# A change to a kernel

A Trainium2 kernel in raw Bass. Each change is traced through the code before it is run; then its result is given, and at the end why.

## The inputs

From the reference program:

~~~python
D_MODEL = 1024
BATCH = 1
SEQ = 512
DEPTH = 2
CHUNK = 64
N_A_LAYERS = DEPTH // 2
N_B_LAYERS = DEPTH - N_A_LAYERS
A_HEADS = 8
A_HEAD_K = 128
A_HEAD_V = 128
A_QK_WIDTH = A_HEADS * A_HEAD_K
A_V_WIDTH = A_HEADS * A_HEAD_V
A_CONV = 4
A_CONV_WIDTH = 2 * A_QK_WIDTH + A_V_WIDTH
A_IN_WIDTH = 2 * A_QK_WIDTH + 2 * A_V_WIDTH + 2 * A_HEADS
B_HEADS = 16
B_HEAD_DIM = 64
B_WIDTH = B_HEADS * B_HEAD_DIM
LEFT_CHUNKS = 8
BAND = (LEFT_CHUNKS + 1) * CHUNK
REL_CLIP = 256
FFN_DIM = 2816
FFN_CONV = 3
EPS = 1e-6
NEG_INF = -1e30
DEPTH_2 = 1
N_HEADS_SB = 8
HEAD_DIM_SB = 64
D_SB = N_HEADS_SB * HEAD_DIM_SB
N_GROUPS_SGU = 8
GROUP_DIM_SGU = 64
D_SGU = N_GROUPS_SGU * GROUP_DIM_SGU
SGU_CHUNK = 128
Q_BLOCK = 128
IN_WIDTHS = (D_SB, D_SB, D_SB, D_SB, D_SGU, D_SGU, D_SGU, D_MODEL, D_MODEL)
D_IN = 4 * D_SB + 3 * D_SGU + 2 * D_MODEL
_drawn_inputs = setup_inputs
def setup_inputs(seed=0):
    out = dict(first_inputs(seed))
    for name, value in second_inputs(seed + 1).items():
        if name != "x":
            out[name + "_2"] = value
    return out
def setup_inputs(seed=0):
    import zlib
    import numpy as np
    out = dict(_drawn_inputs(seed))
    spreads = {}
    factors = {'a_out_norm': 4.032,
     'kv_norm': 8.0,
     'b_norm': 8.0,
     'b_rel_bias': 5.647,
     'f_norm': 2.693,
     'f_conv_b': 5.509,
     'sgu_ln_g_2': 3.434,
     'sgu_ln_b_2': 3.077,
     'b_spatial_2': 2.938}
    for name, (base, spread) in spreads.items():
        noise = np.random.default_rng([zlib.crc32(name.encode()), seed]).standard_normal(out[name].shape)
        drawn = base * np.exp(spread * noise) if base else spread * noise
        out[name] = __import__('jax').numpy.asarray(drawn.astype(out[name].dtype))
    for name, factor in factors.items():
        out[name] = (out[name] * factor).astype(out[name].dtype)
    return out
~~~

## The kernel

This version passes the check below. Parts that the changes do not touch are left out, as marked.

~~~python
from contextlib import ExitStack
import concourse.bass as bass
from concourse import mybir
F32 = mybir.dt.float32
F32R = mybir.dt.float32r
ALU = mybir.AluOpType
ACT = mybir.ActivationFunctionType
AX_X = mybir.AxisListType.X
P = 128
S = 512
D = 1024
KD = D // P
NC = S // P
HA = 8
F = 2816
KF = F // P
KH = KF // 2
PAIRS = 8
SBP = 4
GPP = 4
EPS = 1e-6
NEG = -1e30
EXT = S - 1 + P
TRI = 10 * P
SEG = [6 * P, 3 * P, P, 0]
LEVELS = [2, 4, 8, 16, 32, 64]
C_ID, C_ONE, C_CUM, C_SUF, C_M1, C_INCL2, C_NEGD, C_LEV = 0, 1, 2, 3, 4, 5, 7, 8
NCONST = C_LEV + len(LEVELS)
G_A, G_KV, G_B, G_F, G_FIN, G_2, G_FIN2 = 0, 8, 16, 24, 40, 48, 56
V_ACONV = 64
V_FCONV = V_ACONV + 96
V_FBIAS = V_FCONV + 264
V_AOUT = V_FBIAS + 88
NVEC = V_AOUT + 1
FROM_ONE_DVE = ("biased", "gy_ready", "mg_lo_ready", "mg_ready", "mixed_read", "ob_lo_ready", "sk_o_ready")
FROM_ONE_ACT = ("at_o_read", "mg_hi_ready", "o_ln", "probT_ready")
class Stage:
    def __init__(self, n, bodies, kc, slots, first, landed, src):
        self.n, self.bodies, self.kc, self.slots = n, bodies, kc, slots
        self.first, self.landed, self.src = first, landed, src
        self.follow = None
    def number(self, i, j):
        return i * self.n + (self.first + j)
# ... lines 44 to 59 left out
ORDER = ["delta", "a_out", "up0", "down0", "attn", "b_out", "up1", "down1", "stick_z", "stick", "sgu", "merge", "out"]
def build(nc, xT, w8, w11, w_gates, consts, vecs, a_log, dt_bias, rel_flip, ln_gb, w_spat, b_spat, outT,
# ... lines 62 to 65 left out
    with ctx:
        top = [16512]
        LIMIT = 229344
        def sb(name, shape, dt=F32, at=None):
            size = 4
            for d in shape[1:]:
                size *= d
            size = (size + 31) // 32 * 32
            where = top[0] if at is None else at
            assert where + size <= LIMIT, (name, where + size - LIMIT)
            if at is None:
                top[0] = where + size
            return nc.alloc_sbuf_tensor_at(name, list(shape), dt, offset=where)
        class Region:
            def __init__(self, start):
                self.at = start
            def sb(self, name, shape, dt=F32):
                size = 4
                for d in shape[1:]:
                    size *= d
                t = sb(name, shape, dt, at=self.at)
                self.at += (size + 31) // 32 * 32
                return t
        made = {}
        def ev(name):
            if name not in made:
                made[name] = ctx.enter_context(nc.semaphore(name))
            return made[name]
# ... lines 94 to 205 left out
        acc = ctx.enter_context(nc.psum_tensor("acc", [P, 3, S], F32))
        pa = ctx.enter_context(nc.psum_tensor("pa", [P, 2, S], F32))
        pb = ctx.enter_context(nc.psum_tensor("pb", [P, S], F32))
        pc = ctx.enter_context(nc.psum_tensor("pc", [P, S], F32))
        pd = ctx.enter_context(nc.psum_tensor("pd", [P, S], F32))
        ext_dram = nc.dram_tensor("ext_dram", [2 * PAIRS, EXT], F32, kind="Internal").ap()
        bias_dram = nc.dram_tensor("bias_dram", [2 * PAIRS, P, S], F32, kind="Internal").ap()
        row_dram = nc.dram_tensor("row_dram", [2, HA * NC, P], F32, kind="Internal").ap()
# ... lines 214 to 218 left out
        acc_done, acc_free = ev("acc_done"), ev("acc_free")
        def raw(s, j):
            return wraw[:, j * KH * P:(j * KH + s.kc) * P]
        def split(s, j, part):
            room = 2 * KH if s.slots == 2 else 2 * KD
            at = (j % s.slots) * room + part * s.kc
            return wsplit[:, at * P:(at + s.kc) * P]
        for name, after in zip(stages, stages[1:]):
            if st[name].slots == st[after].slots:
                st[name].follow = st[after]
        def normed(k):
            return tmp[:, k % 4, :] if k % 4 < 2 else tmp_more[:, k % 4 - 2, :]
        def chunks(ap):
            return ap.rearrange("p (t q) -> p t q", t=NC)
        def over_chunks(ap):
            return ap.unsqueeze(1).to_broadcast([P, NC, P])
        def each(eng, count, body):
            if count > 1:
                with eng.Fori(0, count - 1) as i:
                    body(i, False)
            body(count - 1, True)
        def each_ahead(eng, count, body):
            with eng.Fori(0, count - 2) as i:
                body(i, 2)
            body(count - 2, 1)
            body(count - 1, 0)
# ... lines 245 to 255 left out
            def load(s, i, j):
                dram = w8 if s.kc == KD else w11
                sp.dma_start(raw(s, j), dram[i * s.n + (s.src + j), :, :]).then_inc(raw_landed[j], 16)
# ... lines 259 to 302 left out
            def load_rows(i):
                pool.dma_start(crow[:], row_src[0, i, :].partition_broadcast(P)).then_inc(ev("crow_landed"), 16)
                pool.dma_start(brow[:], row_src[1, i, :].partition_broadcast(P)).then_inc(ev("brow_landed"), 16)
# ... lines 306 to 313 left out
                def load_bias(i):
                    pool.dma_start(bias[:], bias_dram.rearrange("(i e) p x -> i p e x", e=2)[i, :, :, :]
                                   ).then_inc(ev("bias_landed"), 16)
# ... lines 317 to 331 left out
                def weights_of(i):
                    nc.gpsimd.tensor_copy(wcur[:], wsp[:].rearrange("p (i e) t -> p i e t", e=2)[:, i, :, :]
                                          ).then_inc(ev("wcur_ready"), 1)
# ... lines 335 to 339 left out
        def _(pe):
            mm = nc.tensor.matmul
            turn = nc.tensor.transpose
            def product(s, j, out, a, b, k0, k1, x_at=0, first=0, last=None):
                last = s.kc - 1 if last is None else last
                whi = split(s, j, 0).rearrange("p (k n) -> p k n", k=s.kc)
                wlo = split(s, j, 1).rearrange("p (k n) -> p k n", k=s.kc)
                for k in range(k0, k1):
                    mm(out, whi[:, k, :], a[:, x_at + k, :], start=(k == first), stop=False)
                    mm(out, whi[:, k, :], b[:, x_at + k, :], start=False, stop=False)
                    m = mm(out, wlo[:, k, :], a[:, x_at + k, :], start=False, stop=(k == last))
                return m
            def tile(s, i, j, a=xhi, b=xlo, k0=0, k1=KD):
                if k0 == 0:
                    pe.wait_ge(w_lo_ready, s.number(i, j) + 1)
                    if s.first >= 32 or not isinstance(i, int) or s.number(i, j) >= s.slots:
                        pe.wait_ge(acc_free, s.number(i, j) + 1 - s.slots)
                m = product(s, j, acc[:, j % s.slots, :], a, b, k0, k1)
                if k1 == KD:
                    m.then_inc(acc_done, 1)
            def norm(n):
                pe.wait_ge(ev("ssq_added"), KD * (n + 1))
                mm(pd[:], ones, ssq[:], start=True, stop=True).then_inc(ev("norm_sum"), 1)
            def opening(s, m, i=0, js=(0, 1), a=xhi, b=xlo):
                lag = 3
                for k in range(KD + (lag if len(js) > 1 else 0)):
                    if k < KD:
                        pe.wait_ge(ev("x_lo_ready"), KD * m + k + 1)
                        tile(s, i, js[0], a, b, k0=k, k1=k + 1)
                    if len(js) > 1 and k >= lag:
                        tile(s, i, js[1], a, b, k0=k - lag, k1=k - lag + 1)
            pe.wait_ge(ev("consts_landed"), 32)
# ... lines 372 to 395 left out
            NL = len(LEVELS)
            def qk_norms(i):
                pe.wait_ge(ev("qk_squared"), i + 1)
                mm(pa[:, 0, :], ones, sq[:, 0, :], start=True, stop=True)
                mm(pa[:, 1, :], ones, sq[:, 1, :], start=True, stop=True).then_inc(ev("qk_sums"), 1)
            def out_pieces(o, hi, lo, ready, count, done, upto):
                if done == 0:
                    pe.wait_ge(acc_free, o.first)
                    pe.wait_ge(ready, count)
                for c in range(done, upto):
                    j, k = c // (KD - 1), c % (KD - 1)
                    tile(o, 0, j, hi, lo, k0=k, k1=k + 1)
            def delta(i, last):
# ... lines 409 to 430 left out
                for n in range(NL):
# ... lines 432 to 447 left out
                    m.then_inc(ev("join_done"), 1)
                    if not last and n in (0, 1, 2, 3):
                        tile(s, i, 2 + (n + 1) // 3, k0=[2, 5, 0, 3][n], k1=[3, 6, 1, 4][n])
                pe.wait_ge(ev("tt_ready"), (i + 1) * (NL + 1))
# ... lines 452 to 477 left out
            def residual(name, a, b):
                s = st[name]
                pe.wait_ge(acc_free, s.first)
                for j in range(s.n):
                    tile(s, 0, j, a, b, k0=KD - 1 if name in ("a_out", "b_out") and j < 2 else 0)
                with pe.Fori(1, s.bodies) as i:
                    for j in range(s.n):
                        tile(s, i, j, a, b)
# ... lines 486 to 506 left out
            def pieces(s, i, done, upto, last_x=(xhi, xlo)):
                while done < upto:
                    j, k0 = done // KD, done % KD
                    k1 = min(KD, k0 + upto - done)
                    tile(s, i, j, *(last_x if j == 2 else (xhi, xlo)), k0=k0, k1=k1)
                    done += k1 - k0
            def attention():
# ... lines 514 to 517 left out
                ahead = [0, 2, 4, 7, 9, 11, 14, 16, 19, 22, 24, 24]
                def body(i, more):
                    pe.wait_ge(acc_free, s.number(i, 1) + 1)
                    pe.wait_ge(ev("probT_ready"), i * 8 + 1)
                    for t in range(NC):
                        m = turn(pb[:, t * P:t * P + P], at_v[:, t * P:t * P + P], ident)
                    m.then_inc(ev("at_v_turned"), 1)
                    pe.wait_ge(acc_free, s.number(i, 2) + 1)
                    pe.wait_ge(ev("at_o_read"), i + 1)
                    for step in range(8 + 3):
                        if step < 8:
                            u, e, b = step, step // 4, step % 4
                            c = slice(64 * e, 64 * e + 64)
                            pe.wait_ge(ev("biased"), (i * 8 + u - 1 if u >= 2 else i * 8) + 1)
                            mm(pa[:, u % 2, 0:(b + 1) * P], at_q[c, b * P:b * P + P], at_k[c, 0:(b + 1) * P],
                               start=True, stop=True).then_inc(ev("scores_done"), 1)
                        if more:
                            pieces(s, i + 1, ahead[step], ahead[step + 1], (xq_hi, xq_lo))
                        else:
                            out_pieces(st["b_out"], ob_hi, ob_lo, ev("ob_lo_ready"), PAIRS, [0, 1, 2, 4, 5, 6, 8, 9, 11, 12, 13][step],
                                       [1, 2, 4, 5, 6, 8, 9, 11, 12, 13, 14][step])
                        if 2 <= step < 10:
                            u, b = step - 2, (step - 2) % 4
                            pe.wait_ge(ev("prob_ready"), i * 8 + (u + 1))
                            if u >= 2:
                                pe.wait_ge(ev("probT_ready"), i * 8 + (u - 1) + 1)
                            else:
                                pe.wait_ge(ev("at_vt_ready"), i + 1)
                            for k in range(b + 1):
                                m = turn([pb, pc][u % 2][:, k * P:k * P + P], prob[:, u % 4, k * P:k * P + P], ident)
                            m.then_inc(ev("prob_turned"), 1)
                        if step >= 3:
                            u, e, b = step - 3, (step - 3) // 4, (step - 3) % 4
                            pe.wait_ge(ev("probT_ready"), i * 8 + (u + 1) + 1)
                            for k in range(b + 1):
                                m = mm(pd[64 * e:64 * e + 64, b * P:b * P + P], at_vt[:, k, 64 * e:64 * e + 64],
                                       probT[:, u % 2, k * P:k * P + P], start=(k == 0), stop=(k == b))
                            m.then_inc(ev("pv_done"), 1)
                each_ahead(pe, PAIRS, body)
            def stick():
                s = st["stick"]
                pe.wait_ge(acc_free, s.first)
                pieces(s, 0, 0, 3 * KD)
                ahead = [0, 2, 5, 8, 11, 13, 15, 17, 19, 20, 20]
                def fill(i, more, done, upto):
                    if more:
                        pieces(s, i + 1, done, upto)
                    else:
                        pieces(st["sgu"], 0, done, upto)
                def outputs(i, e):
                    pe.wait_ge(ev("sw_ready"), i * 8 + (4 * e + 4))
                    for k in range(NC):
                        m = mm(pd[64 * e:64 * e + 64, k * P:S], sk_vt[:, k, 64 * e:64 * e + 64],
                               sw[:, e, SEG[k]:SEG[k] + (4 - k) * P], start=(k == 0), stop=(k == 3))
                    return m
                def body(i, more):
                    pe.wait_ge(acc_free, s.number(i, 2) + 1)
                    for t in range(NC):
                        m = turn(pb[:, t * P:t * P + P], sk_v[:, t * P:t * P + P], ident)
                    m.then_inc(ev("sk_v_turned"), 1)
                    pe.wait_ge(ev("sk_o_ready"), i + 1)
                    for step in range(8 + 2):
                        if step < 8:
                            u, e, k = step, step // 4, 3 - step % 4
                            c = slice(64 * e, 64 * e + 64)
                            if u >= 2:
                                pe.wait_ge(ev("zs_ready"), i * 8 + (u - 1))
                            mm(pa[:, u % 2, 0:(4 - k) * P], sk_k[c, k * P:k * P + P], sk_q[c, k * P:S],
                               start=True, stop=True).then_inc(ev("logits_done"), 1)
                        fill(i, more, ahead[step], ahead[step + 1])
                        if step >= 2:
                            u, e, k = step - 2, (step - 2) // 4, 3 - (step - 2) % 4
                            out = [pb, pc][u % 2]
                            pe.wait_ge(ev("sp_ready"), i * 8 + (u + 1))
                            if u >= 2:
                                pe.wait_ge(ev("drest"), i * 8 + (u - 1))
                            else:
                                pe.wait_ge(ev("sk_vt_ready"), i + 1)
                            for kk in range(k, NC):
                                lhs = cst[:, C_SUF, :] if kk == k else ones
                                m = mm(out[:, (kk - k) * P:(4 - k) * P], lhs, sp[:, e, SEG[kk]:SEG[kk] + (4 - kk) * P],
                                       start=(kk == k), stop=(kk == 3))
                            m.then_inc(ev("suffix_done"), 1)
                        if step == 8:
                            outputs(i, 0)
                    fill(i, more, 20, 24)
                    outputs(i, 1).then_inc(ev("sk_o_done"), 1)
                each_ahead(pe, SBP, body)
            def gating():
                s = st["sgu"]
                pe.wait_ge(acc_free, s.first)
                def body(i, last):
                    pe.wait_ge(acc_free, s.number(i, 0) + 1)
                    for t in range(NC):
                        m = turn(pb[:, t * P:t * P + P], gv[:, t * P:t * P + P], ident)
                    m.then_inc(ev("gv_turned"), 1)
                    if last:
                        tile(st["merge"], 0, 0)
                        tile(st["merge"], 0, 1)
                    else:
                        pieces(s, i + 1, 0, 2 * KD)
                    pe.wait_ge(ev("vn_spatial_ready"), i + 1)
                    pe.wait_ge(ev("wcur_ready"), i + 1)
                    pe.wait_ge(ev("mixed_read"), i + 1)
                    for e in range(2):
                        for t in range(NC):
                            m = mm(pc[64 * e:64 * e + 64, t * P:t * P + P], xc[:, 2 * t + e, :], wcur[:, e, :],
                                   start=True, stop=True)
                    m.then_inc(ev("mixed"), 1)
                    if not last:
                        pieces(s, i + 1, 2 * KD, 3 * KD)
                each(pe, GPP, body)
            def merge():
                s = st["merge"]
                pe.wait_ge(acc_free, s.first)
                def both_up(i):
                    pe.wait_ge(w_lo_ready, s.number(i, 2) + 1)
                    pe.wait_ge(acc_free, s.number(i, 2) - 2)
                    product(s, 2, acc[:, 2, :], ya_hi, ya_lo, 0, 4, last=3)
                    product(s, 2, pa[:, 0, :], yb_hi, yb_lo, 4, 8, x_at=-4, first=4).then_inc(acc_done, 1)
# ... lines 638 to 682 left out
        def _(act):
            A = nc.scalar.activation
            tables = nc.scalar.preload_act_table_set
            def cast(s, i, j):
                act.wait_ge(raw_landed[j], i * 16 + 16 * (s.landed[j] + 1))
                A(split(s, j, 0), raw(s, j), ACT.Copy).then_inc(w_hi_ready, 1)
            def cast_ahead(s, i, j, last):
                act.wait_ge(acc_done, s.number(i, j) + 1)
                if j + s.slots < s.n:
                    cast(s, i, j + s.slots)
                elif not last:
                    cast(s, i + 1, j + s.slots - s.n)
                elif s.follow:
                    cast(s.follow, 0, j + s.slots - s.n)
            def open_stage(name, js=None):
                s = st[name]
                act.wait_ge(acc_done, s.first)
                for j in js or range(s.slots):
                    cast(s, 0, j)
            def cast_x(m, hi):
                for k in range(KD):
                    act.wait_ge(ev("xn_ready"), KD * m + k + 1)
                    A(hi[:, k, :], normed(k), ACT.Copy).then_inc(ev("x_hi_ready"), 1)
            def root(n):
                act.wait_ge(ev("norm_sum"), n + 1)
                A(rstd[:], pd[:], ACT.Ln, bias=eps_d, scale=1.0 / D).then_inc(ev("norm_ln"), 1)
                act.wait_ge(ev("norm_ln"), n + 1)
                A(rstd[:], rstd[:], ACT.Exp, scale=-0.5).then_inc(ev("rstd_ready"), 1)
# ... lines 711 to 738 left out
            def conv_newest(j, head):
                w = vec[:, V_ACONV + 32 * (j - 1):V_ACONV + 32 * j].rearrange("p (h t) -> p h t", t=4)
                A(ys[:, j - 1, :], acc[:, j % 2, :], ACT.Copy, scale=w[:, head, 3:4]).then_inc(ev("conv_newest"), 1)
            def silu(i, j):
                act.wait_ge(acc_free, s.number(i, j) + 1)
                A(ys[:, j - 1, :], ys[:, j - 1, :], ACT.Silu).then_inc(ev("qkv_silu"), 1)
            def square_qk(i):
                act.wait_ge(ev("qkv_silu"), i * 3 + 5)
                A(sq[:, 0, :], ys[:, 0, :], ACT.Square)
                A(sq[:, 1, :], ys[:, 1, :], ACT.Square).then_inc(ev("qk_squared"), 1)
# ... lines 749 to 765 left out
            def qk_norms(i):
                act.wait_ge(ev("qk_sums"), i + 1)
                A(rqk[:], pa[:], ACT.Ln, bias=eps_d).then_inc(ev("rqk_ln"), 1)
                act.wait_ge(ev("rqk_ln"), i + 1)
                A(rqk[:], rqk[:], ACT.Exp, scale=-0.5).then_inc(ev("rqk_ready"), 1)
            def decay(i):
                act.wait_ge(ev("dec_exponent"), i + 1)
                A(dec[:], dec[:], ACT.Exp).then_inc(ev("dec_ready"), 1)
            def delta(i, last, last_qkv=False):
# ... lines 775 to 778 left out
                else:
                    cast_ahead(s, i, 0, False)
                A(ys[:, 3, :], acc[:, 0, :], ACT.Copy).then_inc(acc_free, 1)
                act.wait_ge(ev("k_turned"), i + 1)
# ... lines 783 to 789 left out
                if not last:
                    cast_ahead(s, i, 1, False)
                    conv_newest(1, i + 1)
                    cast_ahead(s, i, 2, False)
                    conv_newest(2, i + 1)
                    tables("silu_and_others")
# ... lines 796 to 834 left out
                delta(i, False)
            delta(HA - 2, False, True)
            delta(HA - 1, True)
            def residual(name, n):
                s = st[name]
                per = s.n // (2 if s.kc == KH else 1)
                tables("natural_log_exp_and_others")
                def body(i, last):
                    for j in range(s.n):
                        end = last and j == s.n - 1
                        if not end:
                            cast_ahead(s, i, j, last)
                        if s.kc == KD or j % 2:
                            m = j if s.kc == KD else j // 2
                            act.wait_ge(acc_free, s.number(i, j) + 1)
                            A(tmp[:, m % 2, :], h[:, i * per + m, :], ACT.Square).then_inc(ev("h_squared"), 1)
                        if end:
                            cast_ahead(s, i, j, last)
                each(act, s.bodies, body)
            def ffn(layer, n):
                s = st[f"up{layer}"]
                w = vec[:, V_FCONV + 132 * layer:V_FCONV + 132 * layer + 132].rearrange("p (g f t) -> p g f t", g=2, t=3)
                wb = vec[:, V_FBIAS + 44 * layer:V_FBIAS + 44 * layer + 44].rearrange("p (g f a) -> p g f a", g=2, a=1)
                tables("silu_and_others")
                def body(i, last):
                    for j in range(4):
                        f, g = i * 2 + j // 2, j % 2
                        cast_ahead(s, i, j, last)
                        A(fy[:, j, :], acc[:, j % 2, :], ACT.Identity, scale=w[:, g, f, 2:3], bias=wb[:, g, f, :]
                          ).then_inc(ev("ffn_newest"), 1)
                        if g == 1:
                            act.wait_ge(acc_free, s.number(i, j - 1) + 1)
                            A(fy[:, j - 1, :], fy[:, j - 1, :], ACT.Silu).then_inc(ev("gate_silu"), 1)
                            act.wait_ge(ev("hid_ready"), f + (KF * layer + 1))
                            A(hid_hi[:, f, :], fy[:, j, :], ACT.Copy).then_inc(ev("hid_hi_ready"), 1)
                each(act, s.bodies, body)
                residual(f"down{layer}", n)
            def attention():
                s = st["attn"]
                for j in range(3):
                    cast_ahead(s, 0, j, False)
                def copy_kv(i):
                    act.wait_ge(acc_done, s.number(i, 1) + 1)
                    A(at_k[:], acc[:, 0, :], ACT.Copy).then_inc(acc_free, 1)
                    A(at_v[:], acc[:, 1, :], ACT.Copy).then_inc(acc_free, 1)
                def copy_q(i):
                    act.wait_ge(acc_done, s.number(i, 2) + 1)
                    A(at_q[:], acc[:, 2, :], ACT.Copy, scale=0.125).then_inc(acc_free, 1)
                copy_kv(0)
                copy_q(0)
                def body(i, more):
                    act.wait_ge(ev("at_v_turned"), i + 1)
                    A(at_vt[:].rearrange("p t q -> p (t q)"), pb[:], ACT.Copy).then_inc(ev("at_vt_ready"), 1)
                    for step in range(8 + 2):
                        if not more and step == 0:
                            open_stage("b_out")
                        if more and step in (4, 8):
                            cast_ahead(s, i + 1, step // 4 - 1, more == 1)
                        if more and step == 8:
                            act.wait_ge(ev("scores_done"), i * 8 + 8)
                            copy_kv(i + 1)
                        if step < 8:
                            u, w = step, (step % 4 + 1) * P
                            act.wait_ge(ev("scored"), i * 8 + (u + 1))
                            A(prob[:, u % 4, 0:w], prob[:, u % 4, 0:w], ACT.Exp, bias=nmax[:, u:u + 1],
                              accum_out=psum_[:, u:u + 1]).then_inc(ev("prob_exp"), 1)
                        if step >= 2:
                            u, w = step - 2, ((step - 2) % 4 + 1) * P
                            act.wait_ge(ev("prob_turned"), i * 8 + (u + 1))
                            if u >= 2:
                                act.wait_ge(ev("pv_done"), i * 8 + (u - 1))
                            A(probT[:, u % 2, 0:w], [pb, pc][u % 2][:, 0:w], ACT.Copy).then_inc(ev("probT_ready"), 1)
                    if more:
                        copy_q(i + 1)
                    act.wait_ge(ev("pv_done"), i * 8 + 8)
                    act.wait_ge(ev("ob_lo_ready"), i + 1)
                    A(at_o[:], pd[:], ACT.Copy).then_inc(ev("at_o_read"), 1)
                    act.wait_ge(ev("at_o_read"), i + 2)
                    A(ob_hi[:, i, :], at_o[:], ACT.Copy).then_inc(ev("ob_hi_ready"), 1)
                    if more:
                        cast_ahead(s, i + 1, 2, more == 1)
                each_ahead(act, PAIRS, body)
            def stick():
                s = st["stick"]
                tables("natural_log_exp_and_others")
                for j in range(3):
                    cast_ahead(s, 0, j, False)
                def copy_kv(i):
                    act.wait_ge(acc_done, s.number(i, 1) + 1)
                    A(sk_k[:], acc[:, 0, :], ACT.Copy).then_inc(acc_free, 1)
                    A(sk_v[:], acc[:, 1, :], ACT.Copy).then_inc(acc_free, 1)
                def copy_q(i):
                    act.wait_ge(acc_done, s.number(i, 2) + 1)
                    A(sk_q[:], acc[:, 2, :], ACT.Copy, scale=0.125).then_inc(acc_free, 1)
                copy_kv(0)
                copy_q(0)
                def body(i, more):
                    act.wait_ge(ev("sk_v_turned"), i + 1)
                    A(sk_vt[:].rearrange("p t q -> p (t q)"), pb[:], ACT.Copy).then_inc(ev("sk_vt_ready"), 1)
                    for step in range(8 + 3):
                        if more and step in (3, 7):
                            cast_ahead(s, i + 1, step // 3 - 1, more == 1)
                        if more and step == 8:
                            act.wait_ge(ev("logits_done"), i * 8 + 8)
                            copy_kv(i + 1)
                        if step < 8:
                            u, e, k = step, step // 4, 3 - step % 4
                            g = slice(SEG[k], SEG[k] + (4 - k) * P)
                            act.wait_ge(ev("logits_done"), i * 8 + (u + 1))
                            A(zs[:, e, g], pa[:, u % 2, 0:(4 - k) * P], ACT.Copy).then_inc(ev("zs_ready"), 1)
                        if 1 <= step < 9:
                            u, e, k = step - 1, (step - 1) // 4, 3 - (step - 1) % 4
                            g = slice(SEG[k], SEG[k] + (4 - k) * P)
                            act.wait_ge(ev("z_abs"), i * 8 + (u + 1))
                            A(sw[:, e, g], sw[:, e, g], ACT.Exp, scale=-1.0).then_inc(ev("z_exp"), 1)
                            act.wait_ge(ev("z_exp"), i * 8 + (u + 1))
                            A(sw[:, e, g], sw[:, e, g], ACT.Ln, bias=1.0).then_inc(ev("z_ln"), 1)
                        if step >= 3:
                            u, e, k = step - 3, (step - 3) // 4, 3 - (step - 3) % 4
                            g = slice(SEG[k], SEG[k] + (4 - k) * P)
                            act.wait_ge(ev("dmasked"), i * 8 + (u + 1))
                            A(sw[:, e, g], zs[:, e, g], ACT.Exp).then_inc(ev("sw_ready"), 1)
                    if more:
                        copy_q(i + 1)
                    act.wait_ge(ev("sk_o_ready"), i + 2)
                    A(ya_hi[:, i, :], sk_o[:], ACT.Copy).then_inc(ev("ya_hi_ready"), 1)
                    if more:
                        cast_ahead(s, i + 1, 2, more == 1)
                each_ahead(act, SBP, body)
            def gating():
                s = st["sgu"]
                def body(i, last):
                    tables("gelu_apprx_tanh_and_others")
                    cast_ahead(s, i, 0, last)
                    A(gv[:], acc[:, 0, :], ACT.Gelu_apprx_tanh).then_inc(acc_free, 1)
                    cast_ahead(s, i, 1, last)
                    cast_ahead(s, i, 2, last)
                    act.wait_ge(ev("gy_ready"), i + 1)
                    A(gu[:], acc[:, 1, :], ACT.Gelu_apprx_tanh).then_inc(acc_free, 1)
                    tables("silu_and_others")
                    A(gz[:], acc[:, 2, :], ACT.Silu).then_inc(acc_free, 1)
                    tables("natural_log_exp_and_others")
                    act.wait_ge(ev("var_ready"), i + 1)
                    A(var[:], var[:], ACT.Ln, bias=eps_d, scale=1.0 / 64).then_inc(ev("var_ln"), 1)
                    act.wait_ge(ev("var_ln"), i + 1)
                    A(var[:], var[:], ACT.Exp, scale=-0.5).then_inc(ev("rvar_ready"), 1)
                    act.wait_ge(ev("gy_ready"), i + 2)
                    A(yb_hi[:, i, :], gy[:], ACT.Copy).then_inc(ev("yb_hi_ready"), 1)
                each(act, GPP, body)
            def merge():
                s = st["merge"]
                tables("sigmoid_and_others")
                def body(i, last):
                    act.wait_ge(ev("mg_hi_ready"), i + 1)
                    act.wait_ge(ev("mg_ready"), i + 1)
                    cast_ahead(s, i, 0, last)
                    A(ga[:, 0, :], acc[:, 0, :], ACT.Sigmoid).then_inc(acc_free, 1)
                    cast_ahead(s, i, 1, last)
                    A(ga[:, 1, :], acc[:, 1, :], ACT.Sigmoid).then_inc(acc_free, 1)
                    cast_ahead(s, i, 2, last)
                    act.wait_ge(ev("mg_ready"), i + 2)
                    A(mg_hi[:, i, :], mg[:, 0, :], ACT.Copy).then_inc(ev("mg_hi_ready"), 1)
                each(act, s.bodies, body)
            n = 1
            if "a_out" in stages:
                residual("a_out", n)
            if "up0" in stages:
                root(n)
                cast_x(1, xhi)
                n += 1
                ffn(0, n)
            if "attn" in stages:
                open_stage("attn", (0, 1))
                root(n)
                open_stage("attn", (2,))
                cast_x(2, xhi)
                cast_x(3, xq_hi)
                n += 1
                attention()
# ... lines 1014 to 1020 left out
            if "stick" in stages:
# ... lines 1022 to 1032 left out
                for j in range(4):
                    cast_ahead(s, 0, j, True)
                    A(sk_z[:, j, :], acc[:, j % 2, :], ACT.Silu).then_inc(acc_free, 1)
                open_stage("stick")
# ... lines 1037 to 1046 left out
        def _(dve):
# ... lines 1048 to 1050 left out
            def low(s, i, j):
                dve.wait_ge(w_hi_ready, s.number(i, j) + 1)
                tt_(split(s, j, 1), raw(s, j), split(s, j, 0).bitcast(F32), ALU.subtract).then_inc(w_lo_ready, 1)
            def low_ahead(s, i, j, last):
                if j + s.slots < s.n:
                    low(s, i, j + s.slots)
                elif not last:
                    low(s, i + 1, j + s.slots - s.n)
                elif s.follow:
                    low(s.follow, 0, j + s.slots - s.n)
            def open_stage(name, js=None):
                s = st[name]
                for j in js or range(s.slots):
                    low(s, 0, j)
            def scale_x(n, m, gain, hi, lo):
                dve.wait_ge(ev("rstd_ready"), n + 1)
                for k in range(KD + 2):
                    if k < KD:
                        if m > 0 or k >= 4:
                            dve.wait_ge(ev("x_lo_ready"), KD * m + max(k - 3, 0))
                        stt(normed(k), h[:, k, :], vec[:, gain + k:gain + k + 1], rstd[:], ALU.mult, ALU.mult
                            ).then_inc(ev("xn_ready"), 1)
                    if k >= 2:
                        dve.wait_ge(ev("x_hi_ready"), KD * m + k - 1)
                        tt_(lo[:, k - 2, :], normed(k - 2), hi[:, k - 2, :].bitcast(F32), ALU.subtract
                            ).then_inc(ev("x_lo_ready"), 1)
            def clear_ssq(n):
                nc.vector.memset(ssq[:], 0.0).then_inc(ev("ssq_cleared"), 1)
                dve.wait_ge(ev("ssq_cleared"), n + 1)
# ... lines 1080 to 1113 left out
            def conv_older(i, j, head, taps=(1, 2, 3)):
                w = vec[:, V_ACONV + 32 * (j - 1):V_ACONV + 32 * j].rearrange("p (h t) -> p h t", t=4)
                if 1 in taps:
                    dve.wait_ge(ev("conv_newest"), i * 3 + (3 + j))
                for d in taps:
                    if d > 1:
                        dve.wait_ge(ev("conv_tap"), i * 6 + (6 + 2 * (j - 1) + d - 1))
                    x = stt(ys[:, j - 1, d:S], acc[:, j % 2, 0:S - d], w[:, head, 3 - d:4 - d], ys[:, j - 1, d:S],
                            ALU.mult, ALU.add)
                    x.then_inc(ev("conv_tap") if d < 3 else acc_free, 1)
# ... lines 1124 to 1139 left out
            NL = len(LEVELS)
# ... lines 1141 to 1165 left out
            def delta(i, last, last_qkv=False):
                def between(gap):
# ... lines 1168 to 1175 left out
                    if gap in (11, 12, 13):
                        conv_older(i, 3, i + 1, (gap - 10,))
                    if gap == 14 and not last_qkv:
                        low(s, i + 1, 1)
                if not last:
# ... lines 1181 to 1232 left out
            with dve.Fori(0, HA - 2) as i:
                delta(i, False)
            delta(HA - 2, False, True)
            delta(HA - 1, True)
            def residual(name, n):
                s = st[name]
                per = s.n // (2 if s.kc == KH else 1)
                clear_ssq(n)
                def body(i, last):
                    for j in range(s.n):
                        m = j if s.kc == KD else j // 2
                        if s.kc == KD or j % 2:
                            dve.wait_ge(acc_done, s.number(i, j) + 1)
                            tt_(h[:, i * per + m, :], h[:, i * per + m, :], acc[:, m % 2, :], ALU.add
                                ).then_inc(acc_free, 1 if s.kc == KD else 2)
                        end = last and j == s.n - 1
                        if not end:
                            low_ahead(s, i, j, last)
                        if s.kc == KD or j % 2:
                            dve.wait_ge(ev("h_squared"), i * per + (KD * n + m + 1))
                            dve.wait_ge(ev("ssq_added"), i * per + (KD * n + m))
                            tt_(ssq[:], ssq[:], tmp[:, m % 2, :], ALU.add).then_inc(ev("ssq_added"), 1)
                        if end:
                            low_ahead(s, i, j, last)
                each(dve, s.bodies, body)
            def ffn(layer, n):
                s = st[f"up{layer}"]
                w = vec[:, V_FCONV + 132 * layer:V_FCONV + 132 * layer + 132].rearrange("p (g f t) -> p g f t", g=2, t=3)
                def body(i, last):
                    for j in range(4):
                        f, g = i * 2 + j // 2, j % 2
                        low_ahead(s, i, j, last)
                        dve.wait_ge(ev("ffn_newest"), i * 4 + (2 * KF * layer + j + 1))
                        stt(fy[:, j, 1:S], acc[:, j % 2, 0:S - 1], w[:, g, f, 1:2], fy[:, j, 1:S], ALU.mult, ALU.add
                            ).then_inc(ev("ffn_tap"), 1)
                        dve.wait_ge(ev("ffn_tap"), i * 4 + (2 * KF * layer + j + 1))
                        stt(fy[:, j, 2:S], acc[:, j % 2, 0:S - 2], w[:, g, f, 0:1], fy[:, j, 2:S], ALU.mult, ALU.add
                            ).then_inc(acc_free, 1)
                        if g == 1:
                            dve.wait_ge(ev("gate_silu"), f + (KF * layer + 1))
                            dve.wait_ge(acc_free, s.number(i, j) + 1)
                            tt_(fy[:, j, :], fy[:, j, :], fy[:, j - 1, :], ALU.mult).then_inc(ev("hid_ready"), 1)
                            dve.wait_ge(ev("hid_hi_ready"), f + (KF * layer + 1))
                            tt_(hid_lo[:, f, :], fy[:, j, :], hid_hi[:, f, :].bitcast(F32), ALU.subtract
                                ).then_inc(ev("hid_lo_ready"), 1)
                each(dve, s.bodies, body)
                residual(f"down{layer}", n)
            def attention():
                s = st["attn"]
                for j in range(3):
                    low_ahead(s, 0, j, False)
                def body(i, more):
                    dve.wait_ge(ev("bias_landed"), i * 16 + 16)
                    for step in range(8 + 1):
                        if not more and step == 0:
                            open_stage("b_out")
                        if more and step in (4, 8):
                            low_ahead(s, i + 1, step // 4 - 1, more == 1)
                        if step < 8:
                            u, e, b = step, step // 4, step % 4
                            w = (b + 1) * P
                            dve.wait_ge(ev("scores_done"), i * 8 + (u + 1))
                            if u >= 4:
                                dve.wait_ge(ev("prob_turned"), i * 8 + (u - 3))
                            tt_(prob[:, u % 4, 0:w], pa[:, u % 2, 0:w], bias[:, e, S - w:S], ALU.add
                                ).then_inc(ev("biased"), 1)
                            dve.wait_ge(ev("biased"), i * 8 + (u + 1) + 1)
                            nc.vector.tensor_reduce(nmax[:, u:u + 1], prob[:, u % 4, 0:w], AX_X, ALU.max, negate=True
                                                    ).then_inc(ev("scored"), 1)
                        if step >= 1:
                            u, w = step - 1, ((step - 1) % 4 + 1) * P
                            dve.wait_ge(ev("prob_exp"), i * 8 + (u + 1))
                            nc.vector.reciprocal(psum_[:, u:u + 1], psum_[:, u:u + 1]).then_inc(ev("prob_rsum"), 1)
                            dve.wait_ge(ev("prob_rsum"), i * 8 + (u + 1))
                            ts_(prob[:, u % 4, 0:w], prob[:, u % 4, 0:w], psum_[:, u:u + 1], None, ALU.mult
                                ).then_inc(ev("prob_ready"), 1)
                    dve.wait_ge(ev("ob_hi_ready"), i + 1)
                    tt_(ob_lo[:, i, :], at_o[:], ob_hi[:, i, :].bitcast(F32), ALU.subtract).then_inc(ev("ob_lo_ready"), 1)
                    if more:
                        low_ahead(s, i + 1, 2, more == 1)
                each_ahead(dve, PAIRS, body)
            def stick():
                s = st["stick"]
                for j in range(3):
                    low_ahead(s, 0, j, False)
                def body(i, more):
                    for step in range(8 + 3):
                        if more and step in (4, 7):
                            low_ahead(s, i + 1, step // 3 - 1, more == 1)
                        if step < 8:
                            u, e, k = step, step // 4, 3 - step % 4
                            g = slice(SEG[k], SEG[k] + (4 - k) * P)
                            dve.wait_ge(ev("zs_ready"), i * 8 + (u + 1))
                            stt(sw[:, e, g], zs[:, e, g], -1.0, zs[:, e, g], ALU.mult, ALU.max).then_inc(ev("z_abs"), 1)
                        if 1 <= step < 9:
                            u, e, k = step - 1, (step - 1) // 4, 3 - (step - 1) % 4
                            g = slice(SEG[k], SEG[k] + (4 - k) * P)
                            dve.wait_ge(ev("z_ln"), i * 8 + (u + 1))
                            stt(sp[:, e, g], zs[:, e, g], 0.0, sw[:, e, g], ALU.max, ALU.add).then_inc(ev("sp_whole"), 1)
                            dve.wait_ge(ev("sp_whole"), i * 8 + (u + 1))
                            tt_(sp[:, e, SEG[k]:SEG[k] + P], sp[:, e, SEG[k]:SEG[k] + P], cst[:, C_INCL2, :], ALU.mult
                                ).then_inc(ev("sp_ready"), 1)
                        if step >= 3:
                            u, e, k = step - 3, (step - 3) // 4, 3 - (step - 3) % 4
                            g = slice(SEG[k], SEG[k] + (4 - k) * P)
                            dve.wait_ge(ev("suffix_done"), i * 8 + (u + 1))
                            tt_(zs[:, e, g], zs[:, e, g], [pb, pc][u % 2][:, 0:(4 - k) * P], ALU.subtract
                                ).then_inc(ev("drest"), 1)
                            dve.wait_ge(ev("drest"), i * 8 + (u + 1))
                            tt_(zs[:, e, SEG[k]:SEG[k] + P], zs[:, e, SEG[k]:SEG[k] + P], cst[:, C_NEGD, :], ALU.add
                                ).then_inc(ev("dmasked"), 1)
                    dve.wait_ge(ev("sk_o_done"), i + 1)
                    tt_(sk_o[:], pd[:], sk_z[:, i, :], ALU.mult).then_inc(ev("sk_o_ready"), 1)
                    dve.wait_ge(ev("ya_hi_ready"), i + 1)
                    tt_(ya_lo[:, i, :], sk_o[:], ya_hi[:, i, :].bitcast(F32), ALU.subtract).then_inc(ev("ya_lo_ready"), 1)
                    if more:
                        low_ahead(s, i + 1, 2, more == 1)
                each_ahead(dve, SBP, body)
            def gating():
                s = st["sgu"]
                def body(i, last):
                    for j in range(3):
                        low_ahead(s, i, j, last)
                    g8 = [P, 2 * NC, 64]
                    turned = pb[:].rearrange("p (g c) -> p g c", c=64)
                    dve.wait_ge(ev("gv_turned"), i + 1)
                    nc.vector.tensor_reduce(mu[:], turned, AX_X, ALU.add).then_inc(ev("vnorm_step"), 1)
                    dve.wait_ge(ev("vnorm_step"), i * 6 + 1)
                    ts_(mu[:], mu[:], 1.0 / 64, None, ALU.mult).then_inc(ev("vnorm_step"), 1)
                    dve.wait_ge(ev("vnorm_step"), i * 6 + 2)
                    tt_(xc[:], turned, mu[:].unsqueeze(2).to_broadcast(g8), ALU.subtract).then_inc(ev("vnorm_step"), 1)
                    dve.wait_ge(ev("vnorm_step"), i * 6 + 3)
                    tt_(xs2[:], xc[:], xc[:], ALU.mult).then_inc(ev("vnorm_step"), 1)
                    dve.wait_ge(ev("vnorm_step"), i * 6 + 4)
                    nc.vector.tensor_reduce(var[:], xs2[:], AX_X, ALU.add).then_inc(ev("var_ready"), 1)
                    dve.wait_ge(ev("rvar_ready"), i + 1)
                    tt_(xc[:], xc[:], var[:].unsqueeze(2).to_broadcast(g8), ALU.mult).then_inc(ev("vnorm_step"), 1)
                    dve.wait_ge(ev("lngb_landed"), 16)
                    x4 = xc[:].rearrange("p (t e) c -> p t (e c)", e=2)
                    dve.wait_ge(ev("vnorm_step"), i * 6 + 5)
                    tt_(x4, x4, over_chunks(lngb[:, 0, i, :]), ALU.mult).then_inc(ev("vnorm_step"), 1)
                    dve.wait_ge(ev("vnorm_step"), i * 6 + 6)
                    tt_(x4, x4, over_chunks(lngb[:, 1, i, :]), ALU.add).then_inc(ev("vn_spatial_ready"), 1)
                    dve.wait_ge(acc_free, s.number(i, 2) + 1)
                    tt_(gu[:], gu[:], gz[:], ALU.mult).then_inc(ev("uz_ready"), 1)
                    dve.wait_ge(ev("mixed"), i + 1)
                    dve.wait_ge(ev("bsp_landed"), 32)
                    tt_(chunks(gy[:]), chunks(pc[:]), over_chunks(bsp[:, i, :]), ALU.add).then_inc(ev("mixed_read"), 1)
                    dve.wait_ge(ev("mixed_read"), i + 2)
                    dve.wait_ge(ev("uz_ready"), i + 1)
                    tt_(gy[:], gy[:], gu[:], ALU.mult).then_inc(ev("gy_ready"), 1)
                    dve.wait_ge(ev("yb_hi_ready"), i + 1)
                    tt_(yb_lo[:, i, :], gy[:], yb_hi[:, i, :].bitcast(F32), ALU.subtract).then_inc(ev("yb_lo_ready"), 1)
                each(dve, GPP, body)
            def merge():
                s = st["merge"]
                def body(i, last):
                    low_ahead(s, i, 0, last)
                    low_ahead(s, i, 1, last)
                    dve.wait_ge(acc_done, s.number(i, 2) + 1)
                    dve.wait_ge(acc_free, s.number(i, 1) + 1)
                    dve.wait_ge(ev("mg_lo_ready"), i + 1)
                    tt_(mg[:, 1, :], pa[:, 0, :], ga[:, 1, :], ALU.mult).then_inc(ev("mg_b"), 1)
                    tt_(mg[:, 0, :], acc[:, 2, :], ga[:, 0, :], ALU.mult).then_inc(acc_free, 1)
                    dve.wait_ge(ev("mg_b"), i + 1)
                    dve.wait_ge(acc_free, s.number(i, 2) + 1)
                    tt_(mg[:, 0, :], mg[:, 0, :], mg[:, 1, :], ALU.add).then_inc(ev("mg_ready"), 1)
                    low_ahead(s, i, 2, last)
                    dve.wait_ge(ev("mg_hi_ready"), i + 2)
                    dve.wait_ge(ev("mg_ready"), i + 2)
                    tt_(mg_lo[:, i, :], mg[:, 0, :], mg_hi[:, i, :].bitcast(F32), ALU.subtract).then_inc(ev("mg_lo_ready"), 1)
# ... lines 1404 to 1424 left out
            if "stick" in stages:
# ... lines 1426 to 1439 left out
                for j in range(4):
                    low_ahead(s, 0, j, True)
                open_stage("stick")
                stick()
# ... lines 1444 to 1468 left out
def _tiles(np, w):
    k, n = w.shape
    return w.reshape(k // P, P, n // P, P).transpose(2, 1, 0, 3)
def kernel(**inputs):
# ... lines 1473 to 1483 left out
    def up(layer):
        t = _tiles(_np, a["f_w_up"][layer])
        return stack([t[:KF], t[KF:]], 1).reshape(2 * KF, P, KD, P)
# ... lines 1487 to 1528 left out
    args = [nc.dram_tensor(k, v.shape, _mybir.dt.from_np(v.dtype), kind="ExternalInput").ap() for k, v in arrays.items()]
    args.append(nc.dram_tensor("outT", [P, KD, S], F32, kind="ExternalOutput").ap())
# ... lines 1531 to 1534 left out
~~~

## The check

Each version is built for the chip and then run in the instruction-level simulator with its race detector on. The run must end, and the outputs must be finite and agree with the reference within bounds. A version can fail by a data race, a semaphore race, a deadlock, NaN or inf, wrong values, a read of memory that it has not written, or a refusal by the build. The simulator fills memory that was never written with NaN and refuses most reads of bytes that still belong to an earlier tile.

## Change 1, to the kernel above

~~~diff
--- before.py
+++ after.py
@@ -571,10 +571,11 @@
                                sw[:, e, SEG[k]:SEG[k] + (4 - k) * P], start=(k == 0), stop=(k == 3))
                     return m
                 def body(i, more):
-                    pe.wait_ge(acc_free, s.number(i, 2) + 1)
+                    pe.wait_ge(acc_free, s.number(i, 1) + 1)
                     for t in range(NC):
                         m = turn(pb[:, t * P:t * P + P], sk_v[:, t * P:t * P + P], ident)
                     m.then_inc(ev("sk_v_turned"), 1)
+                    pe.wait_ge(acc_free, s.number(i, 2) + 1)
                     pe.wait_ge(ev("sk_o_ready"), i + 1)
                     for step in range(8 + 2):
                         if step < 8:
@@ -888,11 +889,6 @@
                     for step in range(8 + 2):
                         if not more and step == 0:
                             open_stage("b_out")
-                        if more and step in (4, 8):
-                            cast_ahead(s, i + 1, step // 4 - 1, more == 1)
-                        if more and step == 8:
-                            act.wait_ge(ev("scores_done"), i * 8 + 8)
-                            copy_kv(i + 1)
                         if step < 8:
                             u, w = step, (step % 4 + 1) * P
                             act.wait_ge(ev("scored"), i * 8 + (u + 1))
@@ -904,6 +900,11 @@
                             if u >= 2:
                                 act.wait_ge(ev("pv_done"), i * 8 + (u - 1))
                             A(probT[:, u % 2, 0:w], [pb, pc][u % 2][:, 0:w], ACT.Copy).then_inc(ev("probT_ready"), 1)
+                        if more and step in (4, 8):
+                            cast_ahead(s, i + 1, step // 4 - 1, more == 1)
+                        if more and step == 8:
+                            act.wait_ge(ev("scores_done"), i * 8 + 8)
+                            copy_kv(i + 1)
                     if more:
                         copy_q(i + 1)
                     act.wait_ge(ev("pv_done"), i * 8 + 8)
@@ -932,11 +933,6 @@
                     act.wait_ge(ev("sk_v_turned"), i + 1)
                     A(sk_vt[:].rearrange("p t q -> p (t q)"), pb[:], ACT.Copy).then_inc(ev("sk_vt_ready"), 1)
                     for step in range(8 + 3):
-                        if more and step in (3, 7):
-                            cast_ahead(s, i + 1, step // 3 - 1, more == 1)
-                        if more and step == 8:
-                            act.wait_ge(ev("logits_done"), i * 8 + 8)
-                            copy_kv(i + 1)
                         if step < 8:
                             u, e, k = step, step // 4, 3 - step % 4
                             g = slice(SEG[k], SEG[k] + (4 - k) * P)
@@ -954,6 +950,11 @@
                             g = slice(SEG[k], SEG[k] + (4 - k) * P)
                             act.wait_ge(ev("dmasked"), i * 8 + (u + 1))
                             A(sw[:, e, g], zs[:, e, g], ACT.Exp).then_inc(ev("sw_ready"), 1)
+                        if more and step in (3, 7):
+                            cast_ahead(s, i + 1, step // 3 - 1, more == 1)
+                        if more and step == 8:
+                            act.wait_ge(ev("logits_done"), i * 8 + 8)
+                            copy_kv(i + 1)
                     if more:
                         copy_q(i + 1)
                     act.wait_ge(ev("sk_o_ready"), i + 2)
@@ -1317,8 +1318,6 @@
                     low_ahead(s, 0, j, False)
                 def body(i, more):
                     for step in range(8 + 3):
-                        if more and step in (4, 7):
-                            low_ahead(s, i + 1, step // 3 - 1, more == 1)
                         if step < 8:
                             u, e, k = step, step // 4, 3 - step % 4
                             g = slice(SEG[k], SEG[k] + (4 - k) * P)
@@ -1341,6 +1340,8 @@
                             dve.wait_ge(ev("drest"), i * 8 + (u + 1))
                             tt_(zs[:, e, SEG[k]:SEG[k] + P], zs[:, e, SEG[k]:SEG[k] + P], cst[:, C_NEGD, :], ALU.add
                                 ).then_inc(ev("dmasked"), 1)
+                        if more and step in (4, 8):
+                            low_ahead(s, i + 1, step // 4 - 1, more == 1)
                     dve.wait_ge(ev("sk_o_done"), i + 1)
                     tt_(sk_o[:], pd[:], sk_z[:, i, :], ALU.mult).then_inc(ev("sk_o_ready"), 1)
                     dve.wait_ge(ev("ya_hi_ready"), i + 1)
~~~

### Trace

1. The hunks, in order.
   - PE `stick` body: the wait before the `sk_v` transposes into `pb` drops from `s.number(i, 2) + 1` to `s.number(i, 1) + 1` on `acc_free`. The old wait now follows the transposes.
   - ACT `attention`: `cast_ahead` at steps 4 and 8 and `copy_kv` at step 8 move from before the exp to after the `probT` copy. This touches `wsplit`, `w_hi_ready`, `at_k`, `at_v` and `acc_free`.
   - ACT `stick`: the same move, for steps 3, 7 and 8.
   - DVE `stick`: `low_ahead` moves to the end of the step, and its steps go from (4, 7) to (4, 8), with `step // 4 - 1`.
   - DVE `attention` is in no hunk.

2. PE `stick`: is `sk_v` written when it is transposed? `copy_kv` increments `acc_free` for `sk_k`, then for `sk_v`, then `copy_q` does for `sk_q`. With n = 3 the second brings the count to `s.number(i, 1) + 1`, so `sk_v` is complete. The first matmul that reads `sk_q` still follows the `s.number(i, 2) + 1` wait.

3. Could those earlier transposes overwrite `pb` while DVE still reads it? The last `pb` reader of body i-1 is `drest` for u = 6. PE ended that body with `outputs(i, 1)`, which waits `sw_ready` for all 8. The eighth `sw_ready` follows the eighth `dmasked`, which follows `drest` for u = 7. That wait closes the overlap, with no need of `copy_q`. For `sk_vt`, ACT writes only after `sk_v_turned`, and matmuls complete in program order, so the old readers are done.

4. ACT `attention`, first trip, i = 0, more = 2. Three casts open the stage and three `cast_ahead(s, 0, j, False)` follow, so weights for i = 0 and i = 1 are cast: `w_hi_ready` stands at `s.number(1, 2) + 1`, which is `s.number(2, 0)`. Three slots are shown by `open_stage("attn", (0, 1))` plus `(2,)`, and by `acc[:, 2, :]`.

5. At step 4, `cast_ahead(s, 1, 0, False)` waits `acc_done` for (1, 0), then calls `cast(s, 2, 0)`, which raises `w_hi_ready` to `s.number(2, 0) + 1`. PE finishes that product at its step 3 (`ahead` 7 to 9 covers piece 7), so `acc_done` is no obstacle. What now stands before this cast on ACT? In the same step: `act.wait_ge(ev("scored"), i * 8 + (u + 1))` with u = 4, so `scored` >= 5, and the waits on `prob_turned` and `pv_done` for u = 2.

6. Who gives the fifth `scored`? DVE's step 4, by `tensor_reduce`. But DVE's step 4 begins with `if more and step in (4, 8): low_ahead(s, i + 1, step // 4 - 1, more == 1)`, unchanged. That is `low(s, 2, 0)`, whose first line is `dve.wait_ge(w_hi_ready, s.number(i, j) + 1)`, i.e. `s.number(2, 0) + 1`. The count is one short of it, and only the ACT cast of step 5 supplies it.

7. Can any other increment break this? `w_hi_ready` is raised by `cast`, and the next cast in ACT's order is the one behind the `scored` wait. `scored` is raised only by the reduce behind `low`. So ACT waits for DVE's u = 4 reduce, and DVE waits for ACT's cast. ACT runs its stream in FIFO order and so does DVE; neither skips ahead. Before the change the cast stood in front of the `scored` wait, and the two matched. Would an earlier `scored` total satisfy 5? By the end of step 3 DVE has raised it four times, so no.

8. Does step 8 matter? There u is not below 8, so no `scored` wait stands in ACT's step 8. ACT waits `prob_turned` for u = 6, which needs `prob_ready` 7 from DVE step 7. That one is harmless; the step 4 cycle alone is fatal.

9. ACT and DVE `stick`: does the same cycle form? ACT casts at the end of step 3, after `dmasked` for u = 0, which DVE gives in step 3. DVE's `low` for it is now at the end of step 4, after all that ACT's step 3 needs. For j = 1, ACT casts at the end of step 7 and DVE lowers at the end of step 8. PE completes tile 1 at its step 6 (`ahead` 15 to 17). No cycle is found. `copy_kv` still waits `logits_done` for all eight.

10. Weighing: the `stick` hunks are ordered. The `attention` hunk makes a two-engine cycle at i = 0, step 4, on every schedule, and no data is corrupted before it. Attention precedes `stick`, so this should be met first: a hang.

Verdict before the run: it deadlocks (chance of passing: 2 in 100).

### Result

The version deadlocked.

~~~text
DeadlockException: Deadlock detected!
simulate(): machine quiescent with 8 timeline(s) still parked — deadlock:
  Core 0: ACT waits for DVE, DVE waits for ACT.
  The program has branches, so an instruction said to be still to come may never run.
  Core 0: ACT is stuck at I-5113 (Activation, kernel.py:895): scored (Sem226) is 4 and must be >= 5. DVE I-7223 (TensorReduce, kernel.py:1301) adds 1 on each pass of its loop, and DVE is stuck in that loop at I-7261; 23 more instructions would add to it.
  Core 0: DVE is stuck at I-7261 (TensorTensor, kernel.py:1054): w_hi_ready (Sem104) is 106 and must be >= 107. ACT I-5129 (Activation, kernel.py:689) would add 1, but comes 5 instructions after I-5113, where ACT is stuck; 59 more instructions would add to it.
  Core 0: PL is stuck at I-8561 (FusedRegOps, just before kernel.py:315): biased (Sem125) is 5 and must be >= 9. DVE I-7219 (TensorTensor, kernel.py:1298) adds 1 on each pass of its loop, and DVE is stuck in that loop at I-7261; 23 more instructions would add to it.
  Core 0: SP is stuck at I-8533 (FusedRegOps, just before kernel.py:258): w_lo_ready (Sem105) is 106 and must be >= 107. DVE I-7261 (TensorTensor, kernel.py:1054) would add 1, but DVE is stuck at it; 59 more instructions would add to it.
  Core 0: PE is stuck at I-2197 (EventSemaphore, just before kernel.py:547): prob_ready (Sem177) is 3 and must be >= 4. DVE I-7233 (TensorScalarPtr, kernel.py:1308) adds 1 on e
~~~

## Trying a fix

Step 6 of the trace found this fault: DVE I-7261 is `low` at its step 4, holding `w_hi_ready` at 106 of 107, while ACT stands at `scored` 4 of 5, before the moved cast. DVE's `low_ahead` must follow its step 4 reduce; that keeps the moved ACT casts.

~~~diff
--- before.py
+++ after.py
@@ -1288,6 +1288,4 @@
                         if not more and step == 0:
                             open_stage("b_out")
-                        if more and step in (4, 8):
-                            low_ahead(s, i + 1, step // 4 - 1, more == 1)
                         if step < 8:
                             u, e, b = step, step // 4, step % 4
@@ -1308,4 +1306,6 @@
                             ts_(prob[:, u % 4, 0:w], prob[:, u % 4, 0:w], psum_[:, u:u + 1], None, ALU.mult
                                 ).then_inc(ev("prob_ready"), 1)
+                        if more and step in (4, 8):
+                            low_ahead(s, i + 1, step // 4 - 1, more == 1)
                     dve.wait_ge(ev("ob_hi_ready"), i + 1)
                     tt_(ob_lo[:, i, :], at_o[:], ob_hi[:, i, :].bitcast(F32), ALU.subtract).then_inc(ev("ob_lo_ready"), 1)
~~~

DVE now gives the fifth `scored` and the fourth `prob_ready` before it waits for the cast, so ACT can pass its step 4. At step 8 the eighth `prob_ready` also comes first, and ACT's step 8 needs only the seventh transpose. The order of `low` calls and all counts stay the same. The `stick` hunks, which this run never reached, are the remaining risk; their steps pair up without a cycle, and `drest` still guards `pb`. Chance of passing: 93 in 100.

The patched version passed the check.

The run confirms that the cycle is gone and that the version passes with every hunk of the change kept; it was not run on a chip. The patch cures the fault. It gives up `low_ahead` at the head of DVE's steps 4 and 8. The forecast's "ACT's step 8 needs only the seventh transpose" is false: ACT also waits there for `acc_done`, `pv_done` and `scores_done`. No run tests the `stick` hunks alone.

## Why change 1 failed

An increment must not stand behind a wait that needs its own waiter's later work. The rule follows from the code's waits and in-order issue. Before the change, ACT cast ahead of its step 4 exp, and that met DVE's early wait. The Trainium skill's page on PSUM makes the ScalarE and VectorE queues strict FIFO, so the same program would hang on a chip (not run).

The trace in hindsight. The forecast of a hang was right. Steps 5 to 7 decided it, and they hold. Step 4 took three weight slots from `open_stage` and `acc[:, 2, :]`, since the stage table is left out; the one-short count in the message agrees. Step 9, on the `stick` hunks, agrees with the patched version, which passed with those hunks kept. Step 8 agrees with the printed waits, but no run tests it: the failing run stops before step 8, and the patched version moves DVE's step 8 `low_ahead` as well.

To carry over. When work that increments a semaphore is moved past a wait on one engine, pair its increment with the other engine's wait for it, and check which waits now stand ahead of each; show that no cycle forms, and move the other half as well where one does.
